# PSUM placement of the sample-state products in the gated delta section

A Trainium2 kernel in raw Bass, reviewed for correctness before it was run.

## The reference

~~~python
import math
import jax, jax.numpy as jnp
from jax import lax
import numpy as np
D_MODEL = 1024
BATCH = 1
SEQ = 256
DEPTH = 2
DEC_BATCH = 8
DEC_SEQ = 4
PAST_LEN = 1024
PAGE_SIZE = 128
N_EVEN = (DEPTH + 1) // 2
N_ODD = DEPTH // 2
H_A = 8
D_A = 64
Q_BLOCK = 128
MIX_A = H_A * D_A
H_B = 4
DK_B = 128
DV_B = 128
CONV_W = 4
DELTA_CHUNK = 64
CONV_DIM = H_B * (2 * DK_B + DV_B)
MIX_B = H_B * DV_B
MIX_EVEN = MIX_A + MIX_B
EVEN_WIDTHS = (MIX_A, MIX_A, MIX_A, H_A, CONV_DIM, H_B, H_B, MIX_B)
EVEN_PROJ = MIX_A * 3 + H_A + CONV_DIM + 2 * H_B + MIX_B
D_C = 2 * D_MODEL
H_C = 8
GD_C = D_C // H_C
CHUNK_C = 128
N_GROUPS = 4
EXPERTS_PER_GROUP = 8
N_EXPERTS = N_GROUPS * EXPERTS_PER_GROUP
TOP_K_INNER = 2
D_EXPERT = 256
EPS = 1e-6
kernel_name = 'fox_deltanet_gmlp_hmoe_step'
def rms_norm(x, w):
    xf = x.astype(jnp.float32)
    y = xf * lax.rsqrt(jnp.mean(xf * xf, axis=-1, keepdims=True) + EPS)
    return (y * w.astype(jnp.float32)).astype(x.dtype)
def layer_norm(x, w, b):
    xf = x.astype(jnp.float32)
    mu = jnp.mean(xf, axis=-1, keepdims=True)
    xc = xf - mu
    y = xc * lax.rsqrt(jnp.mean(xc * xc, axis=-1, keepdims=True) + EPS)
    return (y * w.astype(jnp.float32) + b.astype(jnp.float32)).astype(x.dtype)
def l2_normalize(x):
    return x * lax.rsqrt(jnp.sum(x * x, axis=-1, keepdims=True) + EPS)
def split_cols(z, widths):
    out, start = [], 0
    for w in widths:
        out.append(z[..., start:start + w])
        start += w
    return out
def causal_conv(xc, w):
    L = xc.shape[1] - (CONV_W - 1)
    out = xc[:, 0:L] * w[0]
    for i in range(1, CONV_W):
        out = out + xc[:, i:i + L] * w[i]
    return out
def fox_prompt(q, k, v, logf):
    n, L, H, D = q.shape
    scale = D ** -0.5
    c = jnp.swapaxes(jnp.cumsum(logf, axis=1), 1, 2)
    kpos = jnp.arange(L)
    def block(i):
        start = i * Q_BLOCK
        qb = lax.dynamic_slice_in_dim(q, start, Q_BLOCK, axis=1)
        cq = lax.dynamic_slice_in_dim(c, start, Q_BLOCK, axis=2)
        s = jnp.einsum('nqhd,nkhd->nhqk', qb, k).astype(jnp.float32) * scale
        s = s + cq[..., :, None] - c[:, :, None, :]
        qpos = start + jnp.arange(Q_BLOCK)
        s = jnp.where(kpos[None, :] <= qpos[:, None], s, -jnp.inf)
        p = jax.nn.softmax(s, axis=-1).astype(v.dtype)
        return jnp.einsum('nhqk,nkhd->nqhd', p, v)
    out = lax.map(block, jnp.arange(L // Q_BLOCK))
    return jnp.moveaxis(out, 0, 1).reshape(n, L, H, D)
def fox_sample(q, k, v, logf, k_past, v_past, logf_past):
    n, Q, H, D = q.shape
    P = k_past.shape[1]
    scale = D ** -0.5
    c_past = jnp.cumsum(logf_past.astype(jnp.float32), axis=1)
    c_new = c_past[:, -1:] + jnp.cumsum(logf, axis=1)
    cq = jnp.swapaxes(c_new, 1, 2)
    s_past = jnp.einsum('nqhd,nkhd->nhqk', q, k_past).astype(jnp.float32) * scale
    s_past = s_past + cq[..., :, None] - jnp.swapaxes(c_past, 1, 2)[:, :, None, :]
    s_new = jnp.einsum('nqhd,nkhd->nhqk', q, k).astype(jnp.float32) * scale
    s_new = s_new + cq[..., :, None] - cq[:, :, None, :]
    causal = jnp.arange(Q)[:, None] >= jnp.arange(Q)[None, :]
    s_new = jnp.where(causal, s_new, -jnp.inf)
    p = jax.nn.softmax(jnp.concatenate([s_past, s_new], axis=-1), axis=-1)
    return (jnp.einsum('nhqk,nkhd->nqhd', p[..., :P].astype(v.dtype), v_past)
            + jnp.einsum('nhqk,nkhd->nqhd', p[..., P:].astype(v.dtype), v))
def gated_delta_chunked(q, k, v, g, beta, s0):
    n, L = q.shape[0], q.shape[1]
    C = DELTA_CHUNK
    pad = (-L) % C
    nc = (L + pad) // C
    def to_chunks(a):
        a = jnp.pad(a, [(0, 0), (0, pad)] + [(0, 0)] * (a.ndim - 2))
        a = a.reshape((n, nc, C) + a.shape[2:])
        return jnp.swapaxes(jnp.moveaxis(a, 1, 0), 2, 3)
    qc, kc, vc, gch, bc = to_chunks(q), to_chunks(k), to_chunks(v), to_chunks(g), to_chunks(beta)
    gc = jnp.cumsum(gch, axis=-1)
    idx = jnp.arange(C)
    incl = idx[:, None] >= idx[None, :]
    strict = idx[:, None] > idx[None, :]
    decay = jnp.exp(jnp.where(incl, gc[..., :, None] - gc[..., None, :], -jnp.inf))
    kb = kc * bc[..., None]
    vb = vc * bc[..., None]
    a_mat = jnp.where(strict, jnp.einsum('...id,...jd->...ij', kb, kc) * decay, 0.0)
    eye = jnp.broadcast_to(jnp.eye(C, dtype=jnp.float32), a_mat.shape)
    t_mat = lax.linalg.triangular_solve(a_mat, eye, left_side=True, lower=True, unit_diagonal=True)
    w_v = jnp.einsum('...ij,...je->...ie', t_mat, vb)
    w_k = jnp.einsum('...ij,...jd->...id', t_mat, kb * jnp.exp(gc)[..., None])
    qk = jnp.where(incl, jnp.einsum('...id,...jd->...ij', qc, kc) * decay, 0.0)
    q_dec = qc * jnp.exp(gc)[..., None]
    k_dec = kc * jnp.exp(gc[..., -1:] - gc)[..., None]
    g_last = jnp.exp(gc[..., -1])
    def step(S, xs):
        w_v_c, w_k_c, qk_c, q_dec_c, k_dec_c, gl = xs
        v_new = w_v_c - jnp.einsum('nhcd,nhde->nhce', w_k_c, S)
        o = jnp.einsum('nhcd,nhde->nhce', q_dec_c, S) + jnp.einsum('nhij,nhje->nhie', qk_c, v_new)
        S = S * gl[..., None, None] + jnp.einsum('nhcd,nhce->nhde', k_dec_c, v_new)
        return S, o
    s_final, o = lax.scan(step, s0, (w_v, w_k, qk, q_dec, k_dec, g_last))
    o = jnp.moveaxis(jnp.swapaxes(o, 2, 3), 0, 1).reshape(n, nc * C, H_B, v.shape[-1])
    return o[:, :L], s_final
def even_mixer(h, conv_prefix, s0, past, w_in, w_out, f_bias, conv_w, a_log, dt_bias, o_norm_w):
    n, L, _ = h.shape
    z = jnp.einsum('nld,dc->nlc', h, w_in)
    qa, ka, va, fa, qkv_b, a_b, b_b, g_b = split_cols(z, EVEN_WIDTHS)
    q = qa.reshape(n, L, H_A, D_A)
    k = ka.reshape(n, L, H_A, D_A)
    v = va.reshape(n, L, H_A, D_A)
    logf = jax.nn.log_sigmoid(fa.astype(jnp.float32) + f_bias.astype(jnp.float32))
    if past is None:
        o_a = fox_prompt(q, k, v, logf)
    else:
        o_a = fox_sample(q, k, v, logf, *past)
    xc = jnp.concatenate([conv_prefix.astype(qkv_b.dtype), qkv_b], axis=1)
    new_conv = xc[:, L:]
    conv = jax.nn.silu(causal_conv(xc, conv_w)).astype(jnp.float32)
    qd, kd, vd = split_cols(conv, (H_B * DK_B, H_B * DK_B, H_B * DV_B))
    qd = l2_normalize(qd.reshape(n, L, H_B, DK_B)) * (DK_B ** -0.5)
    kd = l2_normalize(kd.reshape(n, L, H_B, DK_B))
    vd = vd.reshape(n, L, H_B, DV_B)
    g = -jnp.exp(a_log.astype(jnp.float32)) * jax.nn.softplus(a_b.astype(jnp.float32) + dt_bias.astype(jnp.float32))
    beta = jax.nn.sigmoid(b_b.astype(jnp.float32))
    o_b, s_new = gated_delta_chunked(qd, kd, vd, g, beta, s0.astype(jnp.float32))
    o_b = rms_norm(o_b, o_norm_w) * jax.nn.silu(g_b.astype(jnp.float32).reshape(n, L, H_B, DV_B))
    mixed = jnp.concatenate([o_a.reshape(n, L, MIX_A), o_b.reshape(n, L, MIX_B).astype(h.dtype)], axis=-1)
    out = jnp.einsum('nlc,cd->nld', mixed, w_out)
    return out, k, v, logf, s_new, new_conv
def odd_mixer(h, w_in, ln_w, ln_b, w_s, b_s, w_out):
    n, L, _ = h.shape
    z = jax.nn.gelu(jnp.einsum('nld,dc->nlc', h, w_in), approximate=False)
    u, v = z[..., :D_C], z[..., D_C:]
    v = layer_norm(v, ln_w, ln_b)
    pad = (-L) % CHUNK_C
    nc = (L + pad) // CHUNK_C
    vb = jnp.pad(v, ((0, 0), (0, pad), (0, 0))).reshape(n, nc, CHUNK_C, H_C, GD_C)
    idx = jnp.arange(CHUNK_C)
    w_m = jnp.where(idx[:, None] >= idx[None, :], w_s, 0.0).astype(v.dtype)
    mixed = jnp.einsum('hts,ncshd->ncthd', w_m, vb) + jnp.swapaxes(b_s, 0, 1)[None, None, :, :, None]
    mixed = mixed.reshape(n, nc * CHUNK_C, D_C)[:, :L]
    out = jnp.einsum('nlc,cd->nld', u * mixed, w_out)
    return out, v
def hier_moe(h, w_rg, w_re, w_gate, w_up, w_down):
    pg_logits = jnp.einsum('nld,dg->nlg', h, w_rg).astype(jnp.float32)
    pg = jax.nn.softmax(pg_logits, axis=-1)
    g_sel = jnp.argmax(pg_logits, axis=-1)
    p_sel = jnp.take_along_axis(pg, g_sel[..., None], axis=-1)[..., 0]
    le = jnp.einsum('nld,de->nle', h, w_re).astype(jnp.float32)
    le = le.reshape(le.shape[:-1] + (N_GROUPS, EXPERTS_PER_GROUP))
    le_sel = jnp.take_along_axis(le, g_sel[..., None, None], axis=2)[..., 0, :]
    top_v, top_i = lax.top_k(le_sel, TOP_K_INNER)
    weights = p_sel[..., None] * jax.nn.softmax(top_v, axis=-1)
    expert_idx = g_sel[..., None] * EXPERTS_PER_GROUP + top_i
    gates = jnp.sum(jax.nn.one_hot(expert_idx, N_EXPERTS, dtype=jnp.float32) * weights[..., None], axis=-2)
    hg = jnp.einsum('nld,edf->nlef', h, w_gate)
    hu = jnp.einsum('nld,edf->nlef', h, w_up)
    act = jax.nn.silu(hg) * hu * gates.astype(h.dtype)[..., None]
    return jnp.einsum('nlef,efd->nld', act, w_down)
def setup_inputs(seed: int = 0) -> dict:
    key = jax.random.key(seed)
    ks = jax.random.split(key, 32)
    f32 = jnp.float32
    n_pages = PAST_LEN // PAGE_SIZE
    n_used = DEC_BATCH * n_pages
    n_pool = n_used + max(1, n_used // 4)
    def nrm(k, shape, scale):
        return jax.random.normal(k, shape, f32) * scale
    x_prompt = nrm(ks[0], (BATCH, SEQ, D_MODEL), 1.0)
    x_sample = nrm(ks[1], (DEC_BATCH, DEC_SEQ, D_MODEL), 1.0)
    cache_k = nrm(ks[2], (N_EVEN, n_pool, PAGE_SIZE, H_A, D_A), 1.0)
    cache_v = nrm(ks[3], (N_EVEN, n_pool, PAGE_SIZE, H_A, D_A), 1.0)
    cache_logf = jax.nn.log_sigmoid(nrm(ks[4], (N_EVEN, n_pool, PAGE_SIZE, H_A), 1.0) + 3.0)
    state_delta = nrm(ks[5], (N_EVEN, DEC_BATCH, H_B, DK_B, DV_B), 0.1)
    state_conv = nrm(ks[6], (N_EVEN, DEC_BATCH, CONV_W - 1, CONV_DIM), 1.0)
    page_table = jax.random.permutation(ks[7], n_pool)[:n_used].reshape(DEC_BATCH, n_pages).astype(jnp.int32)
    norm_mix = 1.0 + nrm(ks[8], (DEPTH, D_MODEL), 0.02)
    norm_ffn = 1.0 + nrm(ks[9], (DEPTH, D_MODEL), 0.02)
    norm_final = 1.0 + nrm(ks[10], (D_MODEL,), 0.02)
    w_in_even = nrm(ks[11], (N_EVEN, D_MODEL, EVEN_PROJ), D_MODEL ** -0.5)
    w_out_even = nrm(ks[12], (N_EVEN, MIX_EVEN, D_MODEL), MIX_EVEN ** -0.5)
    fox_forget_bias = jax.random.uniform(ks[13], (N_EVEN, H_A), f32, minval=1.0, maxval=4.0)
    dn_conv_w = nrm(ks[14], (N_EVEN, CONV_W, CONV_DIM), CONV_W ** -0.5)
    dn_a_log = jnp.log(jax.random.uniform(ks[15], (N_EVEN, H_B), f32, minval=1.0, maxval=16.0))
    dt = jnp.exp(jax.random.uniform(ks[16], (N_EVEN, H_B), f32, minval=math.log(1e-3), maxval=math.log(1e-1)))
    dn_dt_bias = dt + jnp.log(-jnp.expm1(-dt))
    dn_norm_w = 1.0 + nrm(ks[17], (N_EVEN, DV_B), 0.02)
    w_in_odd = nrm(ks[18], (N_ODD, D_MODEL, 2 * D_C), D_MODEL ** -0.5)
    gm_ln_w = 1.0 + nrm(ks[19], (N_ODD, D_C), 0.02)
    gm_ln_b = nrm(ks[20], (N_ODD, D_C), 0.02)
    gm_spatial_w = nrm(ks[21], (N_ODD, H_C, CHUNK_C, CHUNK_C), CHUNK_C ** -0.5)
    gm_spatial_b = 1.0 + nrm(ks[22], (N_ODD, H_C, CHUNK_C), 0.02)
    w_out_odd = nrm(ks[23], (N_ODD, D_C, D_MODEL), D_C ** -0.5)
    moe_router_group = nrm(ks[24], (DEPTH, D_MODEL, N_GROUPS), D_MODEL ** -0.5)
    moe_router_expert = nrm(ks[25], (DEPTH, D_MODEL, N_EXPERTS), D_MODEL ** -0.5)
    moe_w_gate = nrm(ks[26], (DEPTH, N_EXPERTS, D_MODEL, D_EXPERT), D_MODEL ** -0.5)
    moe_w_up = nrm(ks[27], (DEPTH, N_EXPERTS, D_MODEL, D_EXPERT), D_MODEL ** -0.5)
    moe_w_down = nrm(ks[28], (DEPTH, N_EXPERTS, D_EXPERT, D_MODEL), D_EXPERT ** -0.5)
    return {'x_prompt': x_prompt, 'x_sample': x_sample, 'cache_k': cache_k, 'cache_v': cache_v,
            'cache_logf': cache_logf, 'state_delta': state_delta, 'state_conv': state_conv,
            'page_table': page_table, 'norm_mix': norm_mix, 'norm_ffn': norm_ffn, 'norm_final': norm_final,
            'w_in_even': w_in_even, 'w_out_even': w_out_even, 'fox_forget_bias': fox_forget_bias,
            'dn_conv_w': dn_conv_w, 'dn_a_log': dn_a_log, 'dn_dt_bias': dn_dt_bias, 'dn_norm_w': dn_norm_w,
            'w_in_odd': w_in_odd, 'gm_ln_w': gm_ln_w, 'gm_ln_b': gm_ln_b, 'gm_spatial_w': gm_spatial_w,
            'gm_spatial_b': gm_spatial_b, 'w_out_odd': w_out_odd, 'moe_router_group': moe_router_group,
            'moe_router_expert': moe_router_expert, 'moe_w_gate': moe_w_gate, 'moe_w_up': moe_w_up,
            'moe_w_down': moe_w_down}
def reference(x_prompt, x_sample, cache_k, cache_v, cache_logf, state_delta, state_conv, page_table,
              norm_mix, norm_ffn, norm_final, w_in_even, w_out_even, fox_forget_bias, dn_conv_w,
              dn_a_log, dn_dt_bias, dn_norm_w, w_in_odd, gm_ln_w, gm_ln_b, gm_spatial_w, gm_spatial_b,
              w_out_odd, moe_router_group, moe_router_expert, moe_w_gate, moe_w_up, moe_w_down):
    n_p = x_prompt.shape[0]
    n_s = x_sample.shape[0]
    past_len = page_table.shape[1] * cache_k.shape[2]
    xp, xs = x_prompt, x_sample
    kp, vp, lfp, sdp, scp = [], [], [], [], []
    ksm, vsm, lfs, sds, scs = [], [], [], [], []
    chunk_v = []
    for layer in range(DEPTH):
        hp = rms_norm(xp, norm_mix[layer])
        hs = rms_norm(xs, norm_mix[layer])
        if layer % 2 == 0:
            e = layer // 2
            prm = (w_in_even[e], w_out_even[e], fox_forget_bias[e], dn_conv_w[e], dn_a_log[e],
                   dn_dt_bias[e], dn_norm_w[e])
            conv0 = jnp.zeros((n_p, CONV_W - 1, CONV_DIM), xp.dtype)
            s0 = jnp.zeros((n_p, H_B, DK_B, DV_B), jnp.float32)
            mp, k1, v1, lf1, sd1, sc1 = even_mixer(hp, conv0, s0, None, *prm)
            past = (cache_k[e, page_table].reshape(n_s, past_len, H_A, D_A),
                    cache_v[e, page_table].reshape(n_s, past_len, H_A, D_A),
                    cache_logf[e, page_table].reshape(n_s, past_len, H_A))
            ms, k2, v2, lf2, sd2, sc2 = even_mixer(hs, state_conv[e], state_delta[e], past, *prm)
            kp.append(k1); vp.append(v1); lfp.append(lf1); sdp.append(sd1); scp.append(sc1)
            ksm.append(k2); vsm.append(v2); lfs.append(lf2); sds.append(sd2); scs.append(sc2)
        else:
            o = layer // 2
            prm = (w_in_odd[o], gm_ln_w[o], gm_ln_b[o], gm_spatial_w[o], gm_spatial_b[o], w_out_odd[o])
            mp, _ = odd_mixer(hp, *prm)
            ms, v_rows = odd_mixer(hs, *prm)
            chunk_v.append(v_rows)
        xp = xp + mp
        xs = xs + ms
        mprm = (moe_router_group[layer], moe_router_expert[layer], moe_w_gate[layer], moe_w_up[layer],
                moe_w_down[layer])
        xp = xp + hier_moe(rms_norm(xp, norm_ffn[layer]), *mprm)
        xs = xs + hier_moe(rms_norm(xs, norm_ffn[layer]), *mprm)
    y_prompt = rms_norm(xp, norm_final)
    y_sample = rms_norm(xs, norm_final)
    return (y_prompt, y_sample, jnp.stack(kp), jnp.stack(vp), jnp.stack(lfp), jnp.stack(sdp), jnp.stack(scp),
            jnp.stack(ksm), jnp.stack(vsm), jnp.stack(lfs), jnp.stack(sds), jnp.stack(scs), jnp.stack(chunk_v))
_drawn_inputs = setup_inputs
def setup_inputs(seed=0):
    import zlib
    import numpy as np
    out = dict(_drawn_inputs(seed))
    spreads = {}
    factors = {'norm_final': 8.526, 'gm_ln_w': 8.554, 'gm_ln_b': 8.414}
    for name, (base, spread) in spreads.items():
        noise = np.random.default_rng([zlib.crc32(name.encode()), seed]).standard_normal(out[name].shape)
        drawn = base * np.exp(spread * noise) if base else spread * noise
        out[name] = __import__('jax').numpy.asarray(drawn.astype(out[name].dtype))
    for name, factor in factors.items():
        out[name] = (out[name] * factor).astype(out[name].dtype)
    return out
~~~

## The kernel before

This version failed with a data race:

~~~text
PsumBankConflict: PSUM bank conflict (core 0): Activation READ(ps) and the earlier DVE READ(ps) both use PSUM bank 5, partitions 0-31, and nothing orders them: the earlier instruction is DVE instruction #423 and engine Activation is only synchronized with DVE instructions through #421. Two engines may not access one 2048-byte PSUM bank within the same 32-partition quadrant at the same time, reads included and whether or not their bytes overlap (here partitions 0-31 on DVE and 0-127 on Activation): the bank is one single-ported RAM per partition and the hardware does not arbitrate. On trn2 the NEFF runs to completion and NRT reports TRAINIUM_NC_ERROR_TYPE_PSUM_COLLISION (NRT_EXEC_COMPLETED_WITH_ERR, code 1004), a colliding read can return corrupted data and a colliding Activation or DVE write is mostly dropped; measured for every pairing of a PE write, an Activation read or write and a DVE read or write in one block, clean across quadrants and across banks. Order the two with a semaphore wait, or put them on different banks. (neuron-cc's scheduler fences such pairs, in a pass concourse does not run; Tile serializes the accesses to each PSUM bank.)
Prior Instruction I-12673 : DVE TensorTensor wait:S[dl_s_ps]>=2 out=[dt.float32@arena_set+29380:[[42104, 32], [1, 128]]] in=[dt.float32@arena_set+32708:[[42104, 32], [1, 128]], dt.float32@ps_set+2560:[[4096, 32], [1, 128]]] op=AluOpType.subtract 
[cut]
~~~

Parts that the change does not touch are left out, as marked.

~~~python
from contextlib import ExitStack
import concourse.bass as bass
from concourse import mybir
F32 = mybir.dt.float32
I32 = mybir.dt.int32
ALU = mybir.AluOpType
ACT = mybir.ActivationFunctionType
AX = mybir.AxisListType
P = 128
D = 1024
KD = D // P
TP, NB, QS = 256, 8, 4
TS = NB * QS
T = TP + TS
TOK = [(0, 128), (128, 128), (256, TS)]
EPS = 1e-6
HA, DA = 8, 64
NPAIR = HA // 2
NPAGE, PG = 8, 128
HB, DB = 4, 128
CW = 4
NCT = 12
XC = (CW - 1) + TP + NB * (CW - 1 + QS)
XS = CW - 1 + TP
BIG = 1.0e30
NG, EG = 4, 8
NE = NG * EG
DE = 256
FT = DE // P
EC = 32
CS = 2 * EC
QE = P // EC
ECODE = 512
NOWHERE = 1.0e6
QC = D // 4
ROUNDS = (TP + TS) // EC
NQ = NE // QE
PC = 2 * NQ + 1
SMALL, REST = 8, 7
SLOTS = 8
MSLOTS, RSLOTS = 3 * QE, 18
UNIT = 2048
EVEN_UNITS, ODD_UNITS, MOE_UNITS = 18, 24, MSLOTS * NQ
X_TURN = 2
DC = 2048
NU = DC // P
HC = 8
SEMS = """x_loaded small_loaded rest_loaded pagetab_loaded ss_done rms_done h_ready hT_ps hT_dve hT_act
# ... lines 49 to 53 left out
 s0_loaded dl_sq dl_ss_ps dl_rms dl_qk dl_tok_ps dl_tok dl_R_ps dl_eR dl_cols_ps dl_cols dl_dt dl_dtx dl_kk_ps dl_kk
 dl_zero dl_qs dl_mt dl_u_ps dl_u dl_t_ps dl_t dl_scaled dl_w_ps dl_w dl_qdec   dl_s_ps dl_s
 dl_o_ps dl_o dl_osq dl_oss_ps dl_orms dl_mixed dl_vexp dl_su_ps dl_su dl_st_out
  x_new ws_loaded ws_ps ws_done   gm_v_ps gm_v gm_u_ps gm_u gm_sum gm_sq
# ... lines 58 to 63 left out
def build(nc, t):
    ctx = ExitStack()
    with ctx:
        def sb(name, shape, dt=F32):
            return ctx.enter_context(nc.sbuf_tensor(name, shape, dt))
        s = Named({n: ctx.enter_context(nc.semaphore(n)) for n in SEMS})
        s_w = [ctx.enter_context(nc.semaphore(f"w_slot{i}")) for i in range(RSLOTS)]
        s_k = [ctx.enter_context(nc.semaphore(f"k_slot{i}")) for i in range(4)]
        s_v = [ctx.enter_context(nc.semaphore(f"v_quad{i}")) for i in range(2)]
        ps = ctx.enter_context(nc.psum_tensor("ps", [P, 8, 512], F32))
# ... lines 74 to 142 left out
        A = 10692
# ... lines 144 to 167 left out
        wqf = wk(A, HB * 2 * NB * (TS + QS))
        wqz = wqf.rearrange("p (a c) -> p a c", a=2 * HB)
        wqd = wqf.rearrange("p (h w b c) -> p h w b c", h=HB, w=2, b=NB)
        v4, q4 = wk(A + 2304, P), wk(A + 2432, P)
        vexp = wk(A, NB, P)
        dLT = wk(A + 4608, 3, HB, P)
# ... lines 174 to 199 left out
        M = (RSLOTS - SLOTS) * UNIT
# ... lines 201 to 241 left out
        WG, WU, WD = t["moe_w_gate"], t["moe_w_up"], t["moe_w_down"]
        COLS = [1544 + c * 256 for c in range(6)] + [3088, 3344] + [c * 256 for c in range(6)]
# ... lines 244 to 254 left out
        RL = MOE_UNITS // MSLOTS
        HOT_AT = MSLOTS * (X_TURN + 1)
        SEQ = [("unit", u) for u in range(HOT_AT)] + [("hot", i) for i in range(3)] + [None] \
# ... lines 258 to 297 left out
        ROWS_FIRST = (2, 0, 1)
# ... lines 299 to 302 left out
        V_ORDER = [(0, 0), (0, 1), (1, 0), (1, 1), "s0", (2, 0), (2, 1), (3, 0), (3, 1), "s1"]
        U_ORDER = [(0, 0), (0, 1), (1, 0), (1, 1), "s0", (2, 0), (2, 1), "s1", (3, 0), (3, 1)]
        NPROJ = len(V_ORDER)
# ... lines 306 to 568 left out
        def _(pe):
# ... lines 570 to 748 left out
                    if pg:
                        mm(b, acx[:, pg - 1, :], one.rearrange("p (j a) -> p j a", j=4), start=False, stop=False,
                           skip_group_check=True)
                mm(ps[:, 2, 0:TS], acx[:, NPAGE - 1, :], one[:, 0:TS], start=True, stop=False,
                   skip_group_check=True)
                mm(ps[:, 2, 0:TS], lfn[0:TS, :], utS, start=False, stop=False, skip_group_check=True)
                mm(ps[:, 2, 0:TS], eg[0:TS, grp, :], negQS, start=False, stop=False, skip_group_check=True)
                if grp:
                    pe.wait_ge(s.sa_o, 3)
                for n in range(32 * grp, 32 * grp + 32):
                    k_transpose(n)
                    if n % 4 == 1 and n > 32 * grp + 1:
                        k_scores(n // 4 - 1)
                k_scores(8 * grp + 7)
                for bl in range(4):
                    for c in range(NPAIR):
                        last = mm(ps[32 * bl:32 * bl + 32, 2, 0:TS], qz[:, NPAIR * (4 * grp + bl) + c, :],
                                  qkT[:, 4 + c, TP:T], start=False, stop=(bl == 3 and c == 3), skip_group_check=True)
                last.then_inc(s.sa_s_ps, 1)
                pe.wait_ge(s.kt_act, 16 * grp + 16)
                pe.wait_ge(s.kt_dve, 16 * grp + 16)
                for j in range(9):
                    if j % 4 == 0:
                        pe.wait_ge(s.sa_exp, 3 * grp + j // 4 + 1)
                    if j == 8:
                        last = tr(ps[0:TS, 7, 0:P], sS[:, 1024:1056], ident[:, :])
                    else:
                        last = tr(ps[:, 5 + j // 4, P * (j % 4):P * (j % 4 + 1)], sS[:, P * j:P * (j + 1)], ident[:, :])
                last.then_inc(s.sa_pt_ps, 1)
                pe.wait_ge(s.sa_pt, grp + 1)
                for qd in range(2):
                    pe.wait_ge(s_v[qd], 256 * (grp + 1))
                    for j in range(4):
                        for bl in range(4):
                            mm(ps[32 * bl:32 * bl + 32, 7, :], sPT[:, 4 * qd + j, 32 * bl:32 * bl + 32],
                               vquad[:, qd, bl, j], start=qd == 0 and j == 0, stop=False, skip_group_check=True)\
                                .then_inc(s.vpage_free, 1)
                for bl in range(4):
                    last = mm(ps[32 * bl:32 * bl + 32, 7, :], sPT[0:TS, 8, 32 * bl:32 * bl + 32], vtok[0:TS, 2, :],
                              start=False, stop=True, skip_group_check=True)
                last.then_inc(s.sa_o_ps, 1)
                pe.wait_ge(s.sa_o, 3 * grp + 1)
                for c in range(NPAIR):
                    last = tr(ps[:, 5, P * c:P * (c + 1)], sO[:, P * c:P * (c + 1)], ident[:, :])
                last.then_inc(s.sa_o_ps, 1)
            pe.wait_ge(s.sa_o, 6)
            pe.wait_ge(s.dl_qk, 8)
            for j in range(6):
                i, (r0, m) = j // 2, TOK[j // 2]
                if j >= 3:
                    pe.wait_ge(s.dl_tok, j - 2)
                for c in range(4):
                    last = tr(ps[0:m, j % 3, P * c:P * (c + 1)], cv[:, (4 if j % 2 == 0 else 8) + c, r0:r0 + m],
                              ident[:, :])
                last.then_inc(s.dl_tok_ps, 1)
            for i in range(3):
                m = TOK[i][1]
                tri = ut if i < 2 else utS
                for h in range(HB):
                    last = mm(ps[:, 3 + i, P * h:P * h + m], bc(gg[0:m, i, h:h + 1], [m, P]), tri,
                              start=True, stop=True)
                last.then_inc(s.dl_R_ps, 1)
            for i in range(3):
                m = TOK[i][1]
                mm(ps[0:m, 6, 4 * i:4 * i + 4], ut if i < 2 else utS, gg[0:m, i, :], start=True, stop=True)
                last = mm(ps[0:m, 6, 16 + 4 * i:20 + 4 * i], one if i < 2 else same, gg[0:m, i, :], start=True,
                          stop=True)
            last.then_inc(s.dl_cols_ps, 1)
            pe.wait_ge(s.dl_tok, 6)
            for i, (r0, m) in enumerate(TOK):
                if i:
                    pe.wait_ge(s.dl_kk, 2 * i)
                for w in range(2):
                    for h in range(HB):
                        last = mm(ps[0:m, w, P * h:P * h + m], cv[:, 4 + h, r0:r0 + m],
                                  cv[:, (4 if w == 0 else 0) + h, r0:r0 + m], start=True, stop=True)
                last.then_inc(s.dl_kk_ps, 1)
            pe.wait_ge(s.dl_kk, 6)
            pe.wait_ge(s.dl_eR, 3)
            pe.wait_ge(s.dl_dt, 12)
            for l in range(7):
                for i in inv_tiles(l):
                    pe.wait_ge(s.dl_mt, inv_no(l, i))
                    pe.wait_ge(s.dl_t, 1 + (2 * inv_no(l - 1, i) if l else 0))
                    u = inv_ps(i, 0)
                    m = TOK[i][1]
                    for h in range(HB):
                        last = mm(u[:, h, :], dMT[0:m, i, h, 0:m], dT[0:m, i, h, 0:m], start=True, stop=True)
                    last.then_inc(s.dl_u_ps, 1)
                for i in inv_tiles(l):
                    m = TOK[i][1]
                    pe.wait_ge(s.dl_u, inv_no(l, i))
                    for h in range(HB):
                        if l < 6:
                            mm(inv_ps(i, 1)[:, h, :], dTT[0:m, i, h, 0:m], dU[0:m, i, h, 0:m], start=True, stop=True)
                    for h in range(HB):
                        last = mm(inv_ps(i, 2)[:, h, :], dU[0:m, i, h, 0:m], dTT[0:m, i, h, 0:m],
                                  start=True, stop=True)
                    last.then_inc(s.dl_t_ps, 1)
            pe.wait_ge(s.dl_scaled, 2)
            pe.wait_ge(s.dl_t, 3 + 2 * inv_no(5, 1))
            for i, (r0, m) in enumerate(TOK):
                for h in range(HB):
                    mm(ps[0:m, 2 * i, P * h:P * (h + 1)], dTT[0:m, i, h, 0:m], vb[0:m, i, h, :], start=True, stop=True)
                for h in range(HB):
                    last = mm(ps[:, 2 * i + 1, P * h:P * h + m], kbe[0:m, i, h, :], dTT[0:m, i, h, 0:m], start=True, stop=True)
                last.then_inc(s.dl_w_ps, 1)
            def state_step(i, bank):
                for h in range(HB):
                    last = mm(ps[:, bank, P * h:P * (h + 1)], kdt[:, i, h, :], wv[:, i, h, :], start=True, stop=True)
                last.then_inc(s.dl_s_ps, 1)
            def from_states():
                for w in range(2):
                    for b in range(NB):
                        for h in range(HB):
                            last = mm(ps[TS * h:TS * (h + 1), 5, P * w:P * (w + 1)], wqz[:, 2 * h + w, TS * b:TS * (b + 1)],
                                      S0[:, HB * b + h, :], start=b == 0, stop=b == NB - 1)
                return last
            pe.wait_ge(s.dl_w, 6)
            state_step(0, 2)
            pe.wait_ge(s.dl_qdec, 1)
            pe.wait_ge(s.s0_loaded, 16)
            from_states().then_inc(s.dl_s_ps, 1)
            pe.wait_ge(s.dl_s, 1)
            for h in range(HB):
                last = mm(ps[:, 3, P * h:P * (h + 1)], wkT[:, 1, h, :], Sp[:, 0, h, :], start=True, stop=True)
            last.then_inc(s.dl_s_ps, 1)
            pe.wait_ge(s.dl_s, 3)
            state_step(1, 2)
            def o_prompt(h):
                b = ps[:, 6 + h % 2, :]
                if h >= 2:
                    pe.wait_ge(s.dl_o, h - 1)
                for i in range(2):
                    mm(b[:, P * i:P * (i + 1)], wv[:, i, h, :], dQK[:, i, h, :], start=(i == 0), stop=False,
                       skip_group_check=True)
                mm(b[:, P:TP], Sp[:, 0, h, :], cv[:, h, P:TP], start=False, stop=False, skip_group_check=True)
            def o_sample(h):
                o, hs = ps[:, 6 + h % 2, TP:T], slice(TS * h, TS * (h + 1))
                mm(o, q4[hs, :], ident[hs, hs], start=False, stop=False, skip_group_check=True)
                mm(o, v4[hs, :], dq4[hs, :], start=False, stop=True, skip_group_check=True).then_inc(s.dl_o_ps, 1)
            o_prompt(0)
            o_prompt(1)
            pe.wait_ge(s.dl_qs, 1)
            o_sample(0)
            o_sample(1)
            for h in (2, 3):
                o_prompt(h)
                o_sample(h)
            def broadcast(h):
                mm(ps[:, (5, 6, 7, 5)[h], 0:T], bc(ident[0:8, h:h + 1], [8, P]), osr[0:8, :], start=True,
                   stop=True).then_inc(s.dl_oss_ps, 1)
            def state_change(j):
                q, h = j // HB, j % HB
                if j >= 2:
                    pe.wait_ge(s.dl_su, j - 1)
                hs = slice(TS * h, TS * (h + 1))
                mm(ps[:, 6 + j % 2, :], k4[hs, :], vexp[hs, 4 * q:4 * q + 4, :], start=True,
                   stop=True).then_inc(s.dl_su_ps, 1)
            pe.wait_ge(s.dl_st_out, 1)
            out_proj(0, 0)
            pe.wait_ge(s.dl_osq, 1)
            for h in range(HB):
                last = mm(ps[0:8, 6, 0:T], osel[:, 7 - h:15 - h], osq[:, h, :], start=h == 0, stop=h == HB - 1)
            last.then_inc(s.dl_oss_ps, 1)
            out_proj(0, 1)
            out_proj(1, 0)
            pe.wait_ge(s.dl_orms, 2)
            for h in range(3):
                broadcast(h)
            out_proj(1, 1)
            pe.wait_ge(s.dl_mixed, 3)
            broadcast(3)
            pe.wait_ge(s.dl_vexp, NB)
            state_change(0)
            state_change(1)
            pe.wait_ge(s.dl_mixed, HB)
            for n in range(4):
                out_proj(2 + n // 2, n % 2)
                if n < 3:
                    state_change(2 * n + 2)
                    state_change(2 * n + 3)
            def moe(layer, n):
                spin(5, 8 if layer == 0 else 4)
                pe.wait_ge(s.x_new, 3 * n)
                pe.wait_ge(s.pool_chain, consts_made + layer + 1)
                for k in range(KD + 2):
                    if k < KD:
                        transpose_k(n, k)
                    if k >= 2:
                        hT_copied(n, k - 2)
                        last = mm(ps[0:36, 4, 0:T], wr[:, layer, k - 2, :], hT[:, k - 2, :], start=k == 2, stop=k == KD + 1)
                last.then_inc(s.rl_ps, 1)
                pe.wait_ge(s.rl_sb, layer + 1)
                for i, (r0, m) in enumerate(TOK):
                    last = tr(ps[0:m, 5, 36 * i:36 * i + 36], lgT[0:36, r0:r0 + m], ident[0:36, 0:36])
                last.then_inc(s.rl_ps, 1)
                spin(0, 14)
                pe.wait_ge(s.rt_oh, layer + 1)
                for i in range(3):
                    rk = ps[:, 4, NE * i:NE * (i + 1)]
                    for j in range(i + 1):
                        n_ = TOK[j][1]
                        mm(rk, (ut if j == i else one)[0:n_, :], ohs[0:n_, j, :], start=j == 0, stop=False)
                    mm(rk, one[0:1, :], esr[0:1, :], start=False, stop=True)
                for j in range(3):
                    n_ = TOK[j][1]
                    last = mm(ps[:, 4, 3 * NE:4 * NE], one[0:n_, :], ohs[0:n_, j, :], start=j == 0, stop=j == 2)
                last.then_inc(s.rank_ps, 1)
                spin(0, 7)
                def round_(r, part):
                    def W(sm_, per, n):
                        pe.wait_ge(sm_, past(layer, r, per, n))
                    first = isinstance(r, int)
                    def gather(q, ks):
                        for k in ks:
                            if k == 0:
                                W(s.p_rdy, NQ, q + 1)
                                if q >= 2:
                                    W(s.xadd, 5 * NQ, 5 * (q - 1))
                                if first and q == 0:
                                    pe.wait_ge(s.h_ready, rows_no(n) + 3)
                            if k >= 3:
                                W((s.xgd, s.xga)[(k - 3) % 2], 4 * NQ, 4 * q + (k - 3) // 2 + 1)
                            for i, (r0, m) in enumerate(TOK):
                                last = mm(ps[:, row_bank(k), 0:P], htok[0:m, i, P * k:P * (k + 1)], pl[0:m, i, :],
                                          start=i == 0, stop=i == 2)
                            last.then_inc(s.g_ps, 1)
                    def gate_up(q, ks):
                        if 0 in ks:
                            for j in range(2 * QE):
# ... lines 980 to 1258 left out
        def _(act):
            n = [0]
            A_ = nc.scalar.activation
# ... lines 1262 to 1268 left out
            def hT_odd(n_, k):
                act.wait_ge(s.hT_ps, KD * n_ + k + 1)
                if n_ % 2:
                    A_(hT[:, k, :], ps[:, k % 4, 0:T], ACT.Copy).then_inc(s.hT_act, 1)
                else:
                    A_(hT[:, k, :], ps[:, k, 0:T], ACT.Copy, scale=nw[:, n_, k:k + 1]).then_inc(s.hT_act, 1)
            def scale_rows(n_, i):
                m = TOK[i][1]
                act.wait_ge(s.rr_done, rms_no(n_) + 1)
                A_(htok[0:m, i, :].rearrange("t (k p) -> t p k", k=KD), x[0:m, i, :].rearrange("t (p k) -> t p k", k=KD),
                   ACT.Copy, scale=rr[0:m, 3 * n_ + i:3 * n_ + i + 1]).then_inc(s.h_ready, 1)
            def square(n_, i):
                m = TOK[i][1]
# ... lines 1282 to 1312 left out
                A_(cv[:, c, 0:TP], craw[:, c, 0:TP], ACT.Silu)
                A_(cv[:, c, TP:T].rearrange("p (b w) -> p b w", b=NB),
                   craw[:, c, XS:XS + NB * 7].rearrange("p (b w) -> p b w", b=NB)[:, :, 0:4],
                   ACT.Silu).then_inc(s.conv_done, 1)
            for c in range(28):
                act.wait_ge(s.proj_ps, c + 1)
                b = ps[:, c % 4, :]
                if c < 12:
                    A_(xc[:, c, 3:XS], b[:, 0:TP], ACT.Copy)
                    A_(xc[:, c, XS:XC].rearrange("p (b w) -> p b w", b=NB)[:, :, 3:7],
                       b[:, TP:T].rearrange("p (b w) -> p b w", b=NB), ACT.Copy).then_inc(s.proj_done, 1)
                elif c < 16:
                    A_(gT[:, c - 12, :], b[:, 0:T], ACT.Silu).then_inc(s.proj_done, 1)
                elif c < 24:
                    A_(qkT[:, c - 16, :], b[:, 0:T], ACT.Copy, scale=DA ** -0.5 if c < 20 else 1.0)\
                        .then_inc(s.proj_done, 1)
                else:
                    A_(vT[:, c - 24, :], b[:, 0:T], ACT.Copy).then_inc(s.proj_done, 1)
                if c == 3:
                    gates()
                    silu_conv(0)
                if 3 <= c < 14:
                    silu_conv(c - 2)
                if c == 14:
                    act.wait_ge(s.proj_done, NCT)
                    A_(cs27[:, :, 0:24].rearrange("p c (b w) -> p c b w", b=NB),
                       xc[:, :, XS:XC].rearrange("p c (b w) -> p c b w", b=NB)[:, :, :, 4:7], ACT.Copy)\
                        .then_inc(s.cs27, 1)
                    A_(cs27[:, :, 24:27], xc[:, :, TP:TP + 3], ACT.Copy).then_inc(s.cs27, 1)
                if c == 16:
                    act.wait_ge(s.conv_done, NCT)
                    A_(dsq[:, :, :], cv[:, 0:8, :], ACT.Square).then_inc(s.dl_sq, 1)
                if c == 24:
                    act.wait_ge(s.dl_ss_ps, 1)
                    A_(rec[0:8, :], ps[0:8, 4, 0:T], ACT.Sqrt, bias=epsb[0:8]).then_inc(s.dl_rms, 1)
            def store_rows(i):
                r0, m = TOK[i]
                for nm, src in (("k", ktok), ("v", vtok)):
                    if i < 2:
                        dst = t[nm + "_prompt"][0, 0, r0:r0 + m].rearrange("l h d -> l (h d)")
                    else:
                        dst = t[nm + "_sample"][0].rearrange("b l h d -> (b l) (h d)")
                    act.dma_start(dst, src[0:m, i, :]).then_inc(s.out_misc, 16)
                dst = t["logf_prompt"][0, 0, r0:r0 + m] if i < 2 else t["logf_sample"][0].rearrange("b l h -> (b l) h")
                act.dma_start(dst, lf[0:m, i, :]).then_inc(s.out_misc, 16)
            ch(A_(fz1[:, 0:1], epsb, ACT.Exp))
            for h in range(HA):
                b = ps[:, h % 2, :]
                if h >= 2:
                    act.wait_ge(s.pa_pt_ps, h - 1)
                for qb, c0, nk in ((0, 0, P), (1, P, TP)):
                    j = 2 * h + qb
                    act.wait_ge(s.pa_max, 2 * h + 2)
                    A_(pP[:, h % 2, c0:c0 + nk], b[:, c0:c0 + nk], ACT.Exp, bias=pmax[:, j:j + 1],
                       accum_out=psm[:, j:j + 1]).then_inc(s.pa_exp, 1)
                act.wait_ge(s.pa_pt_ps, h + 1)
                A_(pPT[:, h % 2, :], ps[:, 2 + h % 2, 0:384], ACT.Copy).then_inc(s.pa_pt, 1)
                if h < 3:
                    act.wait_ge(s.kv_copied, 6)
                    store_rows(h)
            act.wait_ge(s.cst_done, 1)
            act.dma_start(t["conv_sample"][0].rearrange("b w c -> (b w) c"), cst[0:24, :]).then_inc(s.out_misc, 16)
            act.dma_start(t["conv_prompt"][0, 0], cst[24:27, :]).then_inc(s.out_misc, 16)
            for grp in range(2):
                for m in range(32 * grp, 32 * grp + 32, 2):
                    act.wait_ge(s.kt_ps, m + 1)
                    if m >= 4 and m % 4 == 0:
                        act.wait_ge(s.kpage_free, m // 4)
                    A_(kpT[:, m % 4].rearrange("p c (b a) -> p c a b", b=4),
                       ps[:, 3 + m % 5, :].rearrange("p (c a b) -> p c a b", c=NPAIR, b=4),
                       ACT.Copy).then_inc(s.kt_act, 1)
                act.wait_ge(s.sa_max, grp + 1)
                for q in range(2):
                    A_(sS[:, 512 * q:512 * (q + 1)].rearrange("p (j a g) -> p j g a", j=4, g=4),
                       ps[:, q, :].rearrange("p (j g a) -> p j g a", j=4, g=4), ACT.Exp, bias=pmax[:, 16 + grp:17 + grp],
                       accum_out=psx[:, 3 * grp + q:3 * grp + q + 1]).then_inc(s.sa_exp, 1)
                A_(sS[:, 1024:1056], ps[:, 2, 0:TS], ACT.Exp, bias=pmax[:, 16 + grp:17 + grp],
                   accum_out=psx[:, 3 * grp + 2:3 * grp + 3]).then_inc(s.sa_exp, 1)
                act.wait_ge(s.sa_pt_ps, grp + 1)
                ch(A_(sPT[:, 0:8, :], ps[:, 5:7, :].rearrange("p a (b c) -> p (a b) c", c=P), ACT.Copy))
                A_(sPT[0:TS, 8, :], ps[0:TS, 7, 0:P], ACT.Copy).then_inc(s.sa_pt, 1)
            for i in range(3):
                m = TOK[i][1]
                act.wait_ge(s.dl_R_ps, i + 1)
                src = ps[:, 3 + i, :].rearrange("p (h c) -> p h c", h=HB)[:, :, 0:m]
                A_(eR[:, i, :, 0:m], src, ACT.Exp).then_inc(s.dl_eR, 1)
            act.wait_ge(s.dl_cols, 1)
            ch(A_(egc, gcc, ACT.Exp))
            A_(kdc, kdc, ACT.Exp).then_inc(s.dl_cols, 1)
            for i in range(3):
                m = TOK[i][1]
                act.wait_ge(s.dl_dt, 4 * (i + 1))
                A_(dDT[0:m, i, :, 0:m], dDT[0:m, i, :, 0:m], ACT.Exp).then_inc(s.dl_dtx, 1)
            act.wait_ge(s.dl_scaled, 1)
            for i in range(3):
                m = TOK[i][1]
                for h in range(HB):
                    A_(kbe[0:m, i, h, :], kdt[0:m, i, h, :], ACT.Copy, scale=bex[0:m, i, h:h + 1])
                    A_(vb[0:m, i, h, :], vb[0:m, i, h, :], ACT.Copy, scale=beta[0:m, i, h:h + 1])
            act.wait_ge(s.dl_cols, 2)
            for i in range(3):
                m = TOK[i][1]
                for h in range(HB):
                    last = A_(kdt[:, i, h, :] if i < 2 else k4[TS * h:TS * (h + 1), :], kdt[0:m, i, h, :], ACT.Copy,
                              scale=kdc[0:m, i, h:h + 1])
            last.then_inc(s.dl_scaled, 1)
            for i in range(3):
                act.wait_ge(s.dl_w_ps, i + 1)
                src = ps[:, 2 * i + 1, :].rearrange("p (h c) -> p h c", h=HB)
                if i < 2:
                    A_(wkT[:, i], src, ACT.Copy).then_inc(s.dl_w, 1)
                else:
                    act.wait_ge(s.dl_zero, 1)
                    A_(wqd[:, :, 0, :, 0:QS], src[:, :, 0:TS].rearrange("p h (b q) -> p h b q", q=QS), ACT.Copy).then_inc(s.dl_w, 1)
            act.wait_ge(s.dl_s_ps, 2)
            A_(q4, ps[:, 5, P:2 * P], ACT.Copy).then_inc(s.dl_qs, 1)
            for h in range(HB):
                act.wait_ge(s.dl_o_ps, h + 1)
                A_(oT[:, h, :], ps[:, 6 + h % 2, 0:T], ACT.Copy).then_inc(s.dl_o, 1)
            act.wait_ge(s.dl_o, HB)
            A_(osq[:, :, :], oT[:, :, :], ACT.Square).then_inc(s.dl_osq, 1)
            act.wait_ge(s.dl_oss_ps, 1)
            A_(osr[0:8, :], ps[0:8, 6, 0:T], ACT.Sqrt, scale=1.0 / DB, bias=epsb[0:8]).then_inc(s.dl_orms, 1)
            act.wait_ge(s.dl_st_out, 1)
            act.dma_start(t["delta_prompt"][0, 0].rearrange("h k v -> k h v"), Sp[:, 1]).then_inc(s.out_misc, 16)
            act.wait_ge(s.dl_su, 8)
            act.dma_start(t["delta_sample"][0].rearrange("b h k v -> k (b h) v"), S0[:, :, :]).then_inc(s.out_misc, 16)
            def moe(layer, n_):
                norm_stats(n_)
                act.wait_ge(s.rl_ps, 2 * layer + 1)
                A_(lgT[0:36, :], ps[0:36, 4, 0:T], ACT.Copy).then_inc(s.rl_sb, 1)
                scale_rows(n_, 2)
                act.wait_ge(s.rt_e4x, 2 * layer + 1)
                A_(e4, d4, ACT.Exp).then_inc(s.rt_exp2, 1)
                for i in range(2):
                    scale_rows(n_, i)
                act.wait_ge(s.rt_e4x, 2 * layer + 2)
                A_(ex2, ex2, ACT.Exp).then_inc(s.rt_exp2, 1)
                def round_(r, part):
                    first = isinstance(r, int)
                    def W(sm_, per, n):
                        act.wait_ge(sm_, past(layer, r, per, n))
                    def rows_in(q):
                        for k in range(1, KD, 2):
                            W(s.g_ps, KD * NQ, KD * q + k + 1)
                            A_(xgT[:, q % 2, k, :], ps[:, row_bank(k), 0:P], ACT.Copy, scale=nw[:, n_, k:k + 1])\
                                .then_inc(s.xga, 1)
                    def turn(q):
                        W(s.gu_ps, NQ, q + 1)
                        if q >= 2:
                            W(s.act, NQ, q - 1)
                        A_(sg[:, q % 2], ps[:, q % 2, 0:DE], ACT.Silu).then_inc(s.silu, 1)
                        if first and q == 0:
                            for a in (0, 2):
                                act.wait_ge(s.spb_ps, 4 * layer + a + 1)
                                A_(spb[:, a, :], ps[:, (5, 6, 7, 2)[a], 0:T], ACT.Copy).then_inc(s.spb_act, 1)
                        W(s.t_ps, NQ, q + 1)
                        A_(avT[:, q % 2], ps[:, 2, 0:FT * P].rearrange("p (f c) -> p f c", f=FT), ACT.Copy)\
                            .then_inc(s.at_ev, 1)
                        if q + 1 < NQ:
                            rows_in(q + 1)
                        W(s.dn_ps, NQ, q + 1)
                        A_(ysb[:, 0:512], ps[:, 3, :], ACT.Copy).then_inc(s.y_ev, 1)
                        if first and q == X_TURN - 1:
                            act.wait_ge(s.hot_ps, 10 * layer + 2)
                            A_(hot_pT, ps[0:EC, 6, 0:T], ACT.Copy).then_inc(s.hot_act, 1)
                        if first and q == X_TURN:
                            act.wait_ge(s.hot_ps, 10 * layer + 3)
                            A_(hot_sg, ps[0:EC, 6, 0:DE], ACT.Silu).then_inc(s.hot_act, 1)
                            act.wait_ge(s.hot_ps, 10 * layer + 4)
                            A_(hot_avT, ps[:, 7, 0:FT * EC].rearrange("p (f c) -> p f c", f=FT), ACT.Copy)\
                                .then_inc(s.hot_act, 1)
                            act.wait_ge(s.hot_ps, 10 * layer + 5)
                            A_(hot_y[:, 0:512], ps[0:EC, 6, :], ACT.Copy).then_inc(s.hot_act, 1)
                    if part == "turns":
                        rows_in(0)
                        for q in range(NQ - 1):
                            turn(q)
                    else:
                        turn(NQ - 1)
                def opening(ready):
                    A_(fz1[:, 0:1], epsb, ACT.Sqrt)
                    for j, i in enumerate(ROWS_FIRST):
                        ready(j)
                        if layer == 0 and j == 2:
                            for k in range(1, KD, 2):
                                hT_odd(2, k)
                        square(n_ + 1, i)
                        if layer == 1:
                            root(4, j + 1, i, i + 1)
                    if layer == 0:
                        root(2, 3, 0, 3)
                round_(0, "turns")
                with act.If(more(act, layer) > 0):
                    round_(0, "end")
                    with act.Fori(1, ROUNDS) as r:
                        round_(r, "turns")
                        round_(r, "end")
                    opening(lambda j: act.wait_ge(s.x_new, 6 * layer + 6))
                with act.Else():
                    round_(0, "end")
                    opening(lambda j: act.wait_ge(s.xadd, added(layer, j)))
            moe(0, 1)
            act.dma_start(wsn[:, :, :], t["gm_spatial_w"][0].rearrange("h t s -> t h s")).then_inc(s.ws_loaded, 16)
            act.dma_start(bs8[0:HC, :], t["gm_spatial_b"][0]).then_inc(s.ws_loaded, 16)
            act.dma_start(lnw, t["gm_ln_w"][0:1, :].partition_broadcast(P)).then_inc(s.ws_loaded, 16)
            act.dma_start(lnb, t["gm_ln_b"][0:1, :].partition_broadcast(P)).then_inc(s.ws_loaded, 16)
            act.wait_ge(s.rr_done, rms_no(2) + 1)
            def gelu(ev, dst, sums):
                if ev in ("s0", "s1"):
                    for qr in range(4):
                        un = 4 * (ev == "s1") + qr
                        acc_ = {"accum_out": lsum[0:TS, 16 + un:17 + un]} if sums else {}
                        last = A_(dst[0:TS, 2, QC * un:QC * (un + 1)], ps[TS * qr:TS * (qr + 1), 4, 0:QC], ACT.Gelu,
                                  scale=rr[0:TS, 8:9], **acc_)
                else:
                    n, i = ev
                    acc_ = {"accum_out": lsum[:, 8 * i + n:8 * i + n + 1]} if sums else {}
                    last = A_(dst[:, i, 512 * n:512 * (n + 1)], ps[:, (2 * n + i) % 4, :], ACT.Gelu,
                              scale=rr[:, 6 + i:7 + i], **acc_)
                return last
            for ev in V_ORDER:
                act.wait_ge(s.gm_v_ps, v_no(ev))
                gelu(ev, vrow, True).then_inc(s.gm_v, 1)
            for ev in U_ORDER:
                e = u_no(ev)
                act.wait_ge(s.gm_u_ps, e)
                gelu(ev, urow, False).then_inc(s.gm_u, 1)
                if e <= 3:
                    i, m = e - 1, TOK[e - 1][1]
                    act.wait_ge(s.gm_sum, i + 1)
# ... lines 1544 to 1551 left out
            for c in range(NU):
                h, e = c // 2, c % 2
                act.wait_ge(s.gm_t_ps, c + 1)
                A_(uT[:, c, :], ps[:, 7 if e == 0 else 5 + h % 2, 0:T], ACT.Copy).then_inc(s.gm_t, 1)
            act.wait_ge(s.gm_o_ps, 5)
            moe(1, 3)
        @block.vector
        def _(dve):
            V = nc.vector
# ... lines 1561 to 1622 left out
            W_ = XC - 3
# ... lines 1624 to 2122 left out
OUTS = [("y_prompt", (1, TP, D)), ("y_sample", (NB, QS, D)), ("k_prompt", (1, 1, TP, HA, DA)),
# ... lines 2124 to 2127 left out
def kernel(**inputs):
# ... lines 2129 to 2133 left out
    for name, value in inputs.items():
        a = np.ascontiguousarray(value)
        arrays[f"in_{name}"] = a
        t[name] = nc.dram_tensor(f"in_{name}", a.shape, mybir.dt.from_np(a.dtype), kind="ExternalInput").ap()
    for name, shape in OUTS:
        t[name] = nc.dram_tensor(f"out_{name}", shape, F32, kind="ExternalOutput").ap()
# ... lines 2140 to 2143 left out
~~~

## The change

The sample rows of the delta rule need two products with the cached states `S0`: the w_k side, subtracted to give `v4`, and the decayed-q side, copied to `q4`. `from_states()` forms both on the tensor engine, four heads stacked in four 32-partition quadrants. The change gives each product its own PSUM bank, w_k in bank 5 and q in bank 4, so that DVE can evacuate one while Activation evacuates the other. The Activation read of `q4` follows to the new place.

~~~diff
--- before.py
+++ after.py
@@ -860,9 +860,9 @@
             def from_states():
                 for w in range(2):
                     for b in range(NB):
                         for h in range(HB):
-                            last = mm(ps[TS * h:TS * (h + 1), 5, P * w:P * (w + 1)], wqz[:, 2 * h + w, TS * b:TS * (b + 1)],
+                            last = mm(ps[TS * h:TS * (h + 1), 5 - w, 0:P], wqz[:, 2 * h + w, TS * b:TS * (b + 1)],
                                       S0[:, HB * b + h, :], start=b == 0, stop=b == NB - 1)
                 return last
             pe.wait_ge(s.dl_w, 6)
             state_step(0, 2)
@@ -1424,9 +1424,9 @@
                 else:
                     act.wait_ge(s.dl_zero, 1)
                     A_(wqd[:, :, 0, :, 0:QS], src[:, :, 0:TS].rearrange("p h (b q) -> p h b q", q=QS), ACT.Copy).then_inc(s.dl_w, 1)
             act.wait_ge(s.dl_s_ps, 2)
-            A_(q4, ps[:, 5, P:2 * P], ACT.Copy).then_inc(s.dl_qs, 1)
+            A_(q4, ps[:, 4, 0:P], ACT.Copy).then_inc(s.dl_qs, 1)
             for h in range(HB):
                 act.wait_ge(s.dl_o_ps, h + 1)
                 A_(oT[:, h, :], ps[:, 6 + h % 2, 0:T], ACT.Copy).then_inc(s.dl_o, 1)
             act.wait_ge(s.dl_o, HB)
~~~

## The check

The check is the build for the chip, then a run in the instruction-level simulator with its race detector on. The run must end, and the outputs must be finite and agree with the reference within bounds. The ways it can end:

A. it passes
B. a data race: two accesses to the same memory (SBUF, PSUM or DRAM) that nothing orders, a PSUM bank conflict among them
C. a semaphore race: a wait that different increments can meet, or an increment or clear that is not ordered with a wait and can change what the wait sees
D. deadlock or hang: instructions wait on each other for ever, whether the build finds the cycle, the simulator stops, or the run times out
E. NaN or inf turns up in an output or on the way
F. wrong values: finite, but they differ from the reference by more than the check allows
G. a read of memory that was never written or still holds another tile's data, or an access out of bounds
H. the build refuses the kernel: no space, an operand or instruction that the hardware rules do not allow, or a check of the builder such as low-precision accumulation
I. the chip stops the program with an error

## The review, before the run

**The reported conflict.** DVE reads `ps_set+2560`, which is bank 5, columns 0–127, after `dl_s_ps>=2`. Activation read bank 5, columns 128–255, on the same wait, and nothing ordered the two. Now `5 - w` gives bank 5 for w=0 and bank 4 for w=1, both at columns `0:P`. The DVE operand needs no edit, because w=0 stays at bank 5, offset 0. Activation reads `ps[:, 4, 0:P]`. The two readers use different banks, so this pair is closed.

**Earlier users of bank 4 (the place to distrust).** The i=2 step writes `ps[0:m, 2 * i, ...]`, which is bank 4, but only partitions 0–31. `from_states()` now writes all four quadrants, so older readers of partitions 32–127 matter too.
- The wv copy for i=2 lies in the hidden DVE code. The six `dl_w` increments are three from Activation (`wkT` twice, `wqd` once) and, by inference, three DVE copies of wv. `pe.wait_ge(s.dl_w, 6)` stands before `from_states()`.
- Older DVE reads of bank 4 during the inversion precede those copies in DVE's in-order stream.
- Activation's `eR` read of bank 4 precedes its own `dl_w` increments.

PE's increment of `dl_s_ps` to 2 comes after that wait, so the Activation read is ordered after them as well.

**Later users of bank 4.** Until `dl_qs`, PE writes banks 3, 2, 6 and 7 only. `pe.wait_ge(s.dl_qs, 1)` precedes `o_sample(0)`, every `out_proj` and the router matmul into bank 4. Any DVE read of those results waits on PE. DVE's own work in the window is Sp from bank 2, v4 from bank 5 and wv[1] from bank 3.

**Later users of bank 5.** `broadcast(0)` waits `dl_orms` 2, whose second increment should be DVE's reciprocal, issued after the v4 reads.

**Counts.** `dl_s_ps` runs 1 (`state_step(0)`), 2 (`from_states`), 3 (bank 3), 4 (`state_step(1)`). `last` is the w=1, b=7, h=3 matmul, and matmuls finish in order, so value 2 covers both banks. `dl_qs` keeps one increment and one wait. No wait was added, so no new cycle can form.

**Accumulation bits.** Each (w, h) group starts at b=0 and stops at b=7. The Trainium skill's page "PSUM — Partial Sum Buffer" says a starting matmul clears written bits over its bank and written quadrants. Four heads in four quadrants are therefore independent. The printed earlier groups in bank 4 were closed with `start=True, stop=True`. Two banks instead of one only loosens this.

**Layout.** `wqd` has a per-b pitch of 36 and `wqz` slices at pitch 32, so sequence b's four rows land at columns 4b..4b+3 and the rest is zero. Summing over b gives each row its own state. All 128×128 elements of bank 4 are written before the read. `q4` at A+2432 follows `v4` at A+2304 without overlap.

**Downstream.**
- `o_sample` adds q4ᵀ through `ident[hs, hs]` and v4ᵀ·`dq4`, on columns 256–287 whose bits `o_prompt` cleared.
- v4 is ready because PE waited `dl_s` 3, if its increment precedes wv[1]'s in DVE order. The report shows v4's first subtract as DVE #423, two after #421, which fits.
- Row tiles h alternate between banks 6 and 7; reuse among the `o_prompt` and `o_sample` calls waits on `dl_o`, and among the `state_change` calls on `dl_su`.

**Build and numerics.** Shapes, start partitions and dtypes are as in the version that already built and ran to this point. The arithmetic is identical.

The least trusted place is the hidden DVE and `out_proj` code after this point: the earlier run stopped here, so a second conflict behind it is possible. Nothing visible points to one.

Chances: A 0.84, B 0.07, C 0.01, D 0.01, E 0.01, F 0.04, G 0.01, H 0.005, I 0.005.

Forecast: A.

## The result

The version passed the check.

## Why

**What the earlier run decides.** The report names an Activation read and DVE instruction #423, both in bank 5. The DVE operand `ps_set+2560` is bank 5, column 0, since a bank holds 512 fp32. The instruction waits for `dl_s_ps>=2`, and so did Activation's `A_(q4, ps[:, 5, P:2 * P], ACT.Copy)`. Both engines were released by the same PE increment, and "engine Activation is only synchronized with DVE instructions through #421". Disjoint columns did not help, because the rule is per bank and quadrant.

**Why the pair is gone.** With `5 - w`, the w=0 product stays in bank 5 at column 0 and the w=1 product goes to bank 4. The DVE operand therefore needed no edit, and `A_(q4, ps[:, 4, 0:P], ACT.Copy)` reads the other bank. The two reads may still overlap in time, but no longer in a bank.

**One increment covers both banks.** `last` is the matmul of w=1, b=7, h=3, the last of 64. PE matmuls finish in order, so `dl_s_ps` at 2 means that both banks are complete. The count is unchanged: one increment from `state_step(0)`, one from `from_states()`.

**Bank 4 before.** The i=2 matmul into `2 * i` wrote bank 4. `pe.wait_ge(s.dl_w, 6)` stands before `from_states()`. Activation's three increments are printed; the other three come from left-out lines, by inference DVE's copies of wv. Activation's earlier `eR` read of bank 4 precedes its own `dl_w` increments.

**Bank 4 after.** Between `from_states()` and `pe.wait_ge(s.dl_qs, 1)`, PE writes bank 3, bank 2, and banks 6 and 7 through `o_prompt(0)` and `o_prompt(1)`. Nothing printed writes bank 4 there, and all later PE work stands behind that wait.

**Values.** Each head starts at partition `TS * h`, which is 32h, so each group has its own quadrant and a start flag clears no other group's bits. In `wqd` sequence b sits at pitch 36, while `wqz` is sliced at pitch 32. Its rows therefore land at columns 4b to 4b+3, and the zeros around them keep the eight accumulated products apart. The change does not touch this layout of `wqd` and `wqz`.

**Slips that would have broken it (not run).**
- `5 + w` would put q in bank 6. `o_prompt(0)` writes bank 6 before the wait on `dl_qs`, so a PE write could meet the Activation read, with no printed wait between them.
- Bank 3 could meet the `wkT` matmul, which waits for `dl_s` and not for `dl_qs`.
- `4 + w` with the Activation edit kept would give both readers the wrong product.
- Editing only the matmul would leave Activation reading old bytes in bank 5, still beside the DVE read.

**Not settled.** The pass shows that the left-out DVE and `out_proj` lines leave no race that the detector found, but not which lines order them. Ordering the two readers by a semaphore is the tool's other remedy and was not run.

## On a chip

The bank and quadrant rule rests on the tool message and on the Trainium skill's "PSUM — Partial Sum Buffer", both of which report it as measured on trn2, so separate banks should hold on a chip too. No chip run is shown, so final status, real overlap of the two reads and any gain in time stay open.

## The review in hindsight

The forecast was right. The deciding step was to treat bank 4 as a reused buffer: it listed the i=2 matmul and the `eR` read before, closed them with `pe.wait_ge(s.dl_w, 6)`, then listed the banks PE writes up to `pe.wait_ge(s.dl_qs, 1)` and found no 4 among them. It also decoded `ps_set+2560` as bank 5, column 0, which explains why DVE needed no edit.

One step claimed more than the lines carry. "DVE's own work in the window is Sp from bank 2, v4 from bank 5 and wv[1] from bank 3" is stated as fact, though only the v4 read appears, in the report. The step on v4's readiness was rightly hedged with "if its increment precedes wv[1]'s in DVE order": the report, where #423 waits for `dl_s_ps` 2 while the bank 3 product is announced at 3, fits that order, but only the left-out DVE lines could prove it. Both were inferences; neither changed the outcome.

## What to carry to other kernels

When two engines evacuate different columns of one PSUM bank in the same quadrant on the same semaphore value, and nothing else orders them, they can conflict even though both only read; give each a bank of its own or order them by a wait. When a product moves to another bank, list that bank's last users before the move and its next users, reads as well as writes, up to the reader's completion signal, on every quadrant the new output touches. Check that the increment sits on the last matmul over all the banks it announces, and move each reader along with its producer.
